# A change to a kernel

A Trainium2 kernel in Tile. Each change is traced through the code before it is run; then its result is given, and at the end why.

## The inputs

From the reference program:

~~~python
D_MODEL = 1024
BATCH = 1
SEQ = 512
DEPTH = 2
HEAD_DIM = 64
SB_HEADS = 6
RET_HEADS = 6
SB_WIDTH = SB_HEADS * HEAD_DIM
RET_WIDTH = RET_HEADS * HEAD_DIM
S5_WIDTH = D_MODEL - SB_WIDTH - RET_WIDTH
S5_GROUP_CH = 16
S5_GROUPS = S5_WIDTH // S5_GROUP_CH
S5_STATE = 64
D_MIX = SB_WIDTH + RET_WIDTH + S5_WIDTH
D_IN = 3 * SB_WIDTH + 4 * RET_WIDTH + S5_WIDTH
D_FF = ((8 * D_MODEL + 3 * 256 - 1) // (3 * 256)) * 256
CHUNK = 128
N_META = 16
PAD_FRONT = CHUNK - N_META
ROPE_BASE = 10000.0
RMS_EPS = 1e-6
kernel_name = "hymba_sb_retention_s5_hybrid"
_drawn_inputs = setup_inputs
def setup_inputs(seed: int = 0) -> dict:
    key = jax.random.key(seed)
    ks = jax.random.split(key, 24)
    f32 = jnp.float32
    def nrm(k, shape, scale):
        return scale * jax.random.normal(k, shape, f32)
    return {
        'x': nrm(ks[0], (BATCH, SEQ, D_MODEL), 1.0),
        'meta_tokens': nrm(ks[1], (N_META, D_MODEL), 1.0),
        'norm1_g': 1.0 + nrm(ks[2], (DEPTH, D_MODEL), 0.02),
        'w_in': nrm(ks[3], (DEPTH, D_MODEL, D_IN), D_MODEL ** -0.5),
        'sb_q_g': 1.0 + nrm(ks[4], (DEPTH, HEAD_DIM), 0.02),
        'sb_k_g': 1.0 + nrm(ks[5], (DEPTH, HEAD_DIM), 0.02),
        'ret_q_g': 1.0 + nrm(ks[6], (DEPTH, HEAD_DIM), 0.02),
        'ret_k_g': 1.0 + nrm(ks[7], (DEPTH, HEAD_DIM), 0.02),
        'ret_out_g': 1.0 + nrm(ks[8], (DEPTH, RET_WIDTH), 0.02),
        's5_lam_re': -0.5 + nrm(ks[9], (DEPTH, S5_GROUPS, S5_STATE), 0.01),
        's5_lam_im': math.pi * jnp.arange(S5_STATE, dtype=f32) + nrm(ks[10], (DEPTH, S5_GROUPS, S5_STATE), 0.01),
        's5_log_dt': jax.random.uniform(ks[11], (DEPTH, S5_GROUPS), f32, math.log(1e-3), math.log(1e-1)),
        's5_b_re': nrm(ks[12], (DEPTH, S5_GROUPS, S5_STATE, S5_GROUP_CH), (2 * S5_GROUP_CH) ** -0.5),
        's5_b_im': nrm(ks[13], (DEPTH, S5_GROUPS, S5_STATE, S5_GROUP_CH), (2 * S5_GROUP_CH) ** -0.5),
        's5_c_re': nrm(ks[14], (DEPTH, S5_GROUPS, S5_GROUP_CH, S5_STATE), (2 * S5_STATE) ** -0.5),
        's5_c_im': nrm(ks[15], (DEPTH, S5_GROUPS, S5_GROUP_CH, S5_STATE), (2 * S5_STATE) ** -0.5),
        's5_d': nrm(ks[16], (DEPTH, S5_WIDTH), 1.0),
        's5_w_glu': nrm(ks[17], (DEPTH, S5_WIDTH, S5_WIDTH), S5_WIDTH ** -0.5),
        'w_out': nrm(ks[18], (DEPTH, D_MIX, D_MODEL), D_MIX ** -0.5),
        'norm2_g': 1.0 + nrm(ks[19], (DEPTH, D_MODEL), 0.02),
        'w_gate': nrm(ks[20], (DEPTH, D_MODEL, D_FF), D_MODEL ** -0.5),
        'w_up': nrm(ks[21], (DEPTH, D_MODEL, D_FF), D_MODEL ** -0.5),
        'w_down': nrm(ks[22], (DEPTH, D_FF, D_MODEL), D_FF ** -0.5),
    }
def setup_inputs(seed=0):
    import zlib
    import numpy as np
    out = dict(_drawn_inputs(seed))
    spreads = {}
    factors = {'sb_q_g': 8.0,
     'sb_k_g': 8.0,
     'ret_q_g': 5.453,
     'ret_k_g': 5.286,
     'ret_out_g': 5.764,
     's5_lam_re': 64.0,
     's5_lam_im': 30.096,
     's5_log_dt': 31.4,
     's5_b_re': 43.872,
     's5_b_im': 43.472,
     's5_c_re': 42.568,
     's5_c_im': 42.696,
     'norm2_g': 2.967}
    for name, (base, spread) in spreads.items():
        noise = np.random.default_rng([zlib.crc32(name.encode()), seed]).standard_normal(out[name].shape)
        drawn = base * np.exp(spread * noise) if base else spread * noise
        out[name] = jnp.asarray(drawn.astype(out[name].dtype))
    for name, factor in factors.items():
        out[name] = (out[name] * factor).astype(out[name].dtype)
    return out
~~~

## The kernel

This version passes the check below. Parts that the changes do not touch are left out, as marked.

~~~python
import math
from contextlib import ExitStack
import concourse.bass as bass
import concourse.tile as tile
from concourse import mybir
from concourse._compat import with_exitstack
F32 = mybir.dt.float32
F32R = mybir.dt.float32r
BF16 = mybir.dt.bfloat16
AF = mybir.ActivationFunctionType
ALU = mybir.AluOpType
PSUM = bass.MemoryType.PSUM
P = 128
NM = 16
S = 512
T = NM + S
DM = 1024
KD = DM // P
DFF = 2816
NF = DFF // P
HALF = T // 2
NT_SLOTS = 60
AHEAD = 4
WLAG = 1000
LEAD = 200
HOP = 200
DMA = 3500
TICKS = 6
BANKS = 5
GROUPS = 7
HOLD = (2, 0)
WENG = (1, 1, 0)
EPS = 1e-6
Q = 4
NCH = T // Q
C_SQ, C_SK, C_SV, C_RQ, C_RK, C_RV, C_RG, C_U = 0, 384, 768, 1152, 1536, 1920, 2304, 2688
LAYERS = 2
OUT_PARTS = (((0, 1, 2), (6, 7), (3, 4, 5)), ((6, 7), (0, 1, 2), (3, 4, 5)))
FF_PARTS = (8, 8, 6)
KT0 = [0, 128, 256, 384, 400]
G_A = [(0, 0, 272, 0), (1, 128, 272, 272), (2, 256, 272, 416)]
G_B1 = [(0, 272, 528, 0), (1, 272, 528, 256)]
G_B2 = [(2, 272, 528, 0), (3, 384, 528, 256), (4, 512, 528, 400)]
def width(g):
    return g[-1][3] + g[-1][2] - g[-1][1]
PROJ = ("000111uu222333344445555", "uu000333311122244445555")
def proj_order(l):
    o, seen = [], {}
    for c in PROJ[l]:
        i = seen[c] = seen.get(c, -1) + 1
        if c == "u":
            o.append(("u", i))
        elif c in "012":
            o.append((("sq", "sk", "sv")[i], int(c)))
        else:
            o.append((("rq", "rk", "rv", "rg")[i], int(c) - 3))
    return o
def mlp_order():
    o, f0, late = [], 0, []
    for nf in FF_PARTS:
        for f in range(f0, f0 + nf):
            o += [("gate", f, f0, nf), ("up", f, f0, nf)]
            if f == f0:
                o += late
        late = [("down", m, f0, nf) for m in range(KD)]
        f0 += nf
    return o + late
COL = {"sq": C_SQ, "sk": C_SK, "sv": C_SV, "rq": C_RQ, "rk": C_RK, "rv": C_RV, "rg": C_RG, "u": C_U}
@with_exitstack
def hybrid_kernel(ctx, tc, A, out, dbg=None):
    nc = tc.nc
    busy = {"PE": 0.0, "V": 0.0, "SC": 0.0, "G": 0.0}
    now = [None]
    def spend(key, ns):
        t = now[0]
        start = max(busy[key], busy["PE"])
        if t:
            if key != t[3]:
                t[3], t[4] = key, t[1]
            start = max(start, t[4])
            t[1] = max(t[1], start + ns + HOP)
        busy[key] = start + ns
    class Timed:
        def __init__(self, eng, key, fixed, each):
            self.eng, self.key, self.fixed, self.each = eng, key, fixed, each
        def __getattr__(self, name):
            f = getattr(self.eng, name)
            def issue(*a, **k):
                o = k.get("out", a[0] if a else None)
                n = 1
                for d in o.shape[1:]:
                    n *= d
                spend(self.key, self.fixed + self.each * n)
                return f(*a, **k)
            return issue
    V = Timed(nc.vector, "V", 70, 1.05)
    SC = Timed(nc.scalar, "SC", 180, 0.7)
    G = Timed(nc.gpsimd, "G", 110, 2.1)
    def mm(out, lhsT, rhs, start, stop, more=False):
        n = out.shape[-1] / 2.4
        spend("PE", 2 * max(107.0, 2 * n) if rhs.dtype == F32 else max(107.0, n) + 3)
        nc.tensor.matmul(out, lhsT=lhsT, rhs=rhs, start=start, stop=stop, skip_group_check=more)
    class TE:
        @staticmethod
        def transpose(*a):
            spend("PE", 110)
            nc.tensor.transpose(*a)
    cp = ctx.enter_context(tc.tile_pool(name="cp", bufs=1))
    hp = ctx.enter_context(tc.tile_pool(name="hp", bufs=1))
    tp = ctx.enter_context(tc.tile_pool(name="tp", bufs=NT_SLOTS))
    gp = ctx.enter_context(tc.tile_pool(name="gp", bufs=6))
    vp = ctx.enter_context(tc.tile_pool(name="vp", bufs=2))
    wr = ctx.enter_context(tc.tile_pool(name="wr", bufs=2))
    wh = ctx.enter_context(tc.tile_pool(name="wh", bufs=3))
    wl = ctx.enter_context(tc.tile_pool(name="wl", bufs=3))
    mx = ctx.enter_context(tc.tile_pool(name="mx", bufs=8, space=PSUM))
    nc.scalar.preload_act_table_set("natural_log_exp_and_others")
    uid = [0]
    def nm(s):
        uid[0] += 1
        return f"{s}_{uid[0]}"
    def tt(s="t"):
        return tp.tile([P, T], F32, tag="t", name=nm(s))
    def bank(s="b"):
        return mx.tile([P, 512], F32, tag="mx", name=nm(s))
    tasks = []
    def spawn(gen, at=0.0):
        tasks.append([gen, at, None, None, 0.0])
    free = {"bank": BANKS, "group": GROUPS}
    def take(what, n):
        if free[what] < n:
            yield lambda: free[what] >= n
        free[what] -= n
    def banks(n):
        yield from take("bank", n)
    def freed(n, what="bank"):
        free[what] += n
    def tick(most=TICKS):
        done = 0
        for t in list(tasks):
            if done < most and t[1] <= busy["PE"] + LEAD and (t[2] is None or t[2]()):
                tasks.remove(t)
                now[0] = t
                t[3] = None
                try:
                    t[2] = next(t[0])
                    tasks.append(t)
                except StopIteration:
                    pass
                now[0] = None
                done += 1
        return done
    def drain(until=None):
        while tasks and not (until and until()):
            if not tick():
                later = [t[1] for t in tasks if t[2] is None or t[2]()]
                if not later:
                    raise RuntimeError("nothing can go on")
                busy["PE"] = max(busy["PE"], min(later) - LEAD)
    def R_(ap):
        return ap.bitcast(F32R)
    def dump(name, ap):
        if dbg is not None and name in dbg:
            nc.sync.dma_start(out=dbg[name], in_=ap)
    def const(shape, dt, name):
        return cp.tile(shape, dt, tag=name, name=name)
    ident = const([P, P], F32, "ident")
    G.memset(ident, 1.0)
    G.affine_select(out=ident, in_=ident, pattern=[[-1, P]], base=0, channel_multiplier=1,
                    compare_op=ALU.is_equal, fill=0.0)
    identb = const([P, P], BF16, "identb")
    V.tensor_copy(out=identb, in_=ident)
    masks = {}
    for name, g in (("A", G_A), ("B2", G_B2)):
        n = width(g)
        m = masks[n] = const([P, n], BF16, "mask" + name)
        G.memset(m, 0.0)
        for j, q0, q1, o0 in g:
            c = slice(o0, o0 + min(q1 - q0, P))
            G.affine_select(out=m[:, c], in_=m[:, c], pattern=[[1, c.stop - c.start]], base=q0 - KT0[j],
                            channel_multiplier=-1, compare_op=ALU.is_gt, fill=-1e30)
            if j == 4:
                G.affine_select(out=m[:, c], in_=m[:, c], pattern=[[0, c.stop - c.start]], base=KT0[4] - 4 * P,
                                channel_multiplier=1, compare_op=ALU.is_ge, fill=-1e30)
    keep = const([P, P], F32, "keep")
    G.memset(keep, 1.0)
    G.affine_select(out=keep, in_=keep, pattern=[[1, P]], base=0, channel_multiplier=-1,
                    compare_op=ALU.is_ge, fill=0.0)
    tri_f = tt("trif")
    G.memset(tri_f[:, :2 * P], -1.0)
    G.affine_select(out=tri_f[:, :P], in_=tri_f[:, :P], pattern=[[-1, P]], base=0, channel_multiplier=1,
                    compare_op=ALU.is_ge, fill=0.0)
    tri = const([P, P], F32R, "tri")
    V.tensor_copy(out=tri, in_=tri_f[:, :P])
    ones = const([P, P], F32R, "ones")
    V.tensor_copy(out=ones, in_=tri_f[:, P:2 * P])
    G.memset(tri_f[:, :P], 1.0 / DM)
    G.memset(tri_f[:, P:2 * P], 0.0)
    G.memset(tri_f[0:64, P:P + 64], 1.0 / 64)
    G.memset(tri_f[64:128, P + 64:2 * P], 1.0 / 64)
    meanw = const([P, P], F32R, "meanw")
    V.tensor_copy(out=meanw, in_=tri_f[:, :P])
    blk = const([P, P], F32, "blk")
    V.tensor_copy(out=blk, in_=tri_f[:, P:2 * P])
    bias = const([P, 2], F32, "bias")
    G.memset(bias[:, 0:1], EPS)
    G.memset(bias[:, 1:2], 1.0)
    epsb, oneb = bias[:, 0:1], bias[:, 1:2]
    cols = const([P, 98], F32, "cols")
    h = [hp.tile([P, T], F32, tag=f"h{k}", name=f"h{k}") for k in range(KD)]
    class Unit:
        def __init__(self, src, kt, c, lo_eng):
            self.src, self.kt, self.c, self.n, self.lo_eng = src, kt, c, kt * c, lo_eng
            self.r = wr.tile([P, 1024], F32, tag="wr", name=nm("wr"))
            self.a = self.b = None
        def load(self, i=0, pieces=1):
            k = slice(self.kt // pieces * i, self.kt // pieces * (i + 1))
            q = slice(self.c * k.start, self.c * k.stop)
            nc.sync.dma_start(out=self.r[:, q].rearrange("p (k c) -> p k c", c=self.c), in_=self.src[:, k, :])
            return q
        def split(self, q=None):
            if self.a is None:
                self.a = wh.tile([P, 1024], F32R, tag="wh", name=nm("wh"))
                self.b = wl.tile([P, 1024], F32R, tag="wl", name=nm("wl"))
            q = q or slice(0, self.n)
            r, a, b = self.r[:, q], self.a[:, q], self.b[:, q]
            SC.copy(out=a, in_=r)
            yield
            self.lo_eng.tensor_tensor(out=b, in0=r, in1=a.bitcast(F32), op=ALU.subtract)
        def start(self):
            self.parts = self.split()
            spawn(self.drive(), busy["PE"] + WLAG)
        def drive(self):
            yield
            for _ in self.parts:
                yield
        def use(self):
            for _ in self.parts:
                pass
            return tuple(t[:, :self.n].rearrange("p (k c) -> p k c", c=self.c) for t in (self.a, self.b))
    plan, units = [], []
    for l in range(LAYERS):
        for i, (n, p) in enumerate(proj_order(l)):
            plan.append((A["w_in"][l, COL[n] // P + p], KD, P, G if plan and WENG[i % len(WENG)] else V))
        for ks in OUT_PARTS[l]:
            for m in range(KD // 2):
                plan.append((A["w_out"][l, m, :, ks[0]:ks[0] + len(ks), :], len(ks), 2 * P, G if m % 2 else V))
        for kind, i, f0, nf in mlp_order():
            if kind == "down":
                plan.append((A["w_down"][l, i, :, f0:f0 + nf, :], nf, P, V))
            else:
                plan.append((A["w_gate" if kind == "gate" else "w_up"][l, i], KD, P, V))
    used, splits = [0], [0]
    def weight():
        i = used[0]
        used[0] += 1
        while len(units) < min(i + AHEAD, len(plan)):
            units.append(Unit(*plan[len(units)]))
            units[-1].load()
        while splits[0] < min(i + AHEAD - 1, len(plan)):
            units[splits[0]].start()
            splits[0] += 1
        w = units[i].use()
        units[i] = None
        return w
    def open_ps(nt, s="pj"):
        return [bank(s), bank(s)] if nt == T else [bank(s)]
    def spans(nt):
        return [(0, HALF), (HALF, HALF)] if nt == T else [(0, nt)]
    def mm3(ps, w, x, c0=0, nt=T, first=True, last=True, ticks=TICKS):
        a, b = w
        xh, xl = x
        kt = len(xh)
        for k in range(kt):
            for i, (wt, xt) in enumerate(((a, xh), (a, xl), (b, xh))):
                for p, (c, n) in zip(ps, spans(nt)):
                    mm(p[:, :n], lhsT=wt[:, k, :], rhs=xt[k][:, c0 + c:c0 + c + n],
                       start=first and k == 0 and i == 0, stop=last and k == kt - 1 and i == 2)
                tick(ticks)
    def split(src, n=T, lo_eng=None):
        a, b = tt("hi"), tt("lo")
        SC.copy(out=R_(a[:, :n]), in_=src[:, :n])
        (lo_eng or V).tensor_tensor(out=R_(b[:, :n]), in0=src[:, :n], in1=a[:, :n], op=ALU.subtract)
        return R_(a), R_(b)
    def slow_split(src, n=T, lo_eng=None):
        a, b = tt("hi"), tt("lo")
        SC.copy(out=R_(a[:, :n]), in_=src[:, :n])
        yield
        (lo_eng or V).tensor_tensor(out=R_(b[:, :n]), in0=src[:, :n], in1=a[:, :n], op=ALU.subtract)
        yield
        return R_(a), R_(b)
    def rs_from(ps, dst, c0, n):
        SC.activation(dst[:, c0:c0 + n], ps, AF.Ln, bias=epsb)
    def rs_exp(dst):
        SC.activation(dst, dst, AF.Exp, scale=-0.5)
    class Norm:
        def __init__(self, l, gcol):
            self.xh, self.xl = [], []
            self.rr, self.col = tt("R"), gcol + 8 * l
            self.acc = [tt("acc"), tt("acc")]
        def parts(self, k):
            a, b = tt("xh"), tt("xl")
            g = cols[:, self.col + k:self.col + k + 1]
            SC.activation(R_(a), h[k], AF.Copy, scale=g)
            V.scalar_tensor_tensor(out=R_(b), in0=h[k], scalar=g, in1=a, op0=ALU.mult, op1=ALU.subtract)
            self.xh.append(R_(a))
            self.xl.append(R_(b))
        def square(self, k):
            a, e = self.acc[k % 2], (G, V)[k % 2]
            if k < 2:
                SC.activation(a, h[k], AF.Square)
            else:
                s = tt("sq")
                SC.activation(s, h[k], AF.Square)
                e.tensor_tensor(out=a, in0=a, in1=s, op=ALU.add)
            if k == KD - 1:
                a, b = self.acc
                V.tensor_tensor(out=a, in0=a, in1=b, op=ALU.add)
                self.acc = split(a)
        def finish(self):
            a, b = self.acc
            for i in range(2):
                ps = bank("nps")
                c = slice(HALF * i, HALF * i + HALF)
                mm(ps[:, :HALF], lhsT=meanw, rhs=a[:, c], start=True, stop=False)
                mm(ps[:, :HALF], lhsT=meanw, rhs=b[:, c], start=False, stop=True)
                rs_from(ps[:, :HALF], self.rr, HALF * i, HALF)
            rs_exp(self.rr)
        @property
        def x(self):
            return self.xh, self.xl
    def headnorm(t, gcol):
        s = tt("hsq")
        SC.activation(s, t, AF.Square)
        yield
        yield from banks(2)
        pss = []
        for i in range(2):
            ps = bank("hps")
            mm(ps[:, :HALF], lhsT=blk, rhs=s[:, HALF * i:HALF * i + HALF], start=True, stop=True)
            pss.append(ps)
        yield
        for i, ps in enumerate(pss):
            rs_from(ps[:, :HALF], s, HALF * i, HALF)
        rs_exp(s)
        yield
        freed(2)
        V.scalar_tensor_tensor(out=t, in0=t, scalar=cols[:, gcol:gcol + 1], in1=s, op0=ALU.mult, op1=ALU.mult)
        yield
    def sigmoid(dst, src, scale):
        SC.activation(dst, src, AF.Exp, scale=-scale)
        SC.activation(dst, dst, AF.Ln, bias=oneb)
        SC.activation(dst, dst, AF.Exp, scale=-1.0)
    def s5_scalars():
        W = 16
        w = cp.tile([P, 13 * W], F32, tag="s5w", name="s5w")
        dt, x, th, kf, t1, t2, den, fr, fi, sn, cs, q2, pw = (w[:, W * i:W * i + W] for i in range(13))
        big = cp.tile([P, 25 * W], F32, tag="s5p", name="s5p")
        cu, su, mg, ar, ai = (big[:, 5 * W * i:5 * W * i + 5 * W] for i in range(5))
        e = V
        def mul(o, a, b):
            e.tensor_tensor(out=o, in0=a, in1=b, op=ALU.mult)
        def add(o, a, b):
            e.tensor_tensor(out=o, in0=a, in1=b, op=ALU.add)
        def sub(o, a, b):
            e.tensor_tensor(out=o, in0=a, in1=b, op=ALU.subtract)
        def aff(o, a, m, c):
            e.tensor_scalar(out=o, in0=a, scalar1=m, scalar2=c, op0=ALU.mult, op1=ALU.add)
# ... lines 369 to 374 left out
        MAGIC = 12582912.0
# ... lines 376 to 399 left out
        def cmul(o, a, b):
            mul(t1, m_(cu, a), m_(cu, b))
            mul(t2, m_(su, a), m_(su, b))
            sub(m_(cu, o), t1, t2)
            mul(t1, m_(cu, a), m_(su, b))
            mul(t2, m_(su, a), m_(cu, b))
            add(m_(su, o), t1, t2)
            mul(m_(mg, o), m_(mg, a), m_(mg, b))
# ... lines 408 to 415 left out
        V.reciprocal(out=den, in_=den)
# ... lines 417 to 427 left out
    def s5_params(l, engines, scal, par):
        def on(eng):
            return (lambda o, a, b, op=op: eng.tensor_tensor(out=o, in0=a, in1=b, op=op)
                    for op in (ALU.mult, ALU.add, ALU.subtract))
# ... lines 432 to 435 left out
        nc.sync.dma_start(out=braw[:, :512], in_=A["bc"][l])
        now[0][1] = max(now[0][1], busy["PE"]) + DMA
        yield
        def v3(a):
            return a.rearrange("p (t c) -> p t c", c=16)
        def bc(a):
            return a.rearrange("p (t o) -> p t o", o=1).to_broadcast([P, 8, 16])
        def powers(m0, n):
            return (t.rearrange("p (m l t) -> p l t m", l=LAYERS, t=8)[:, l, :, m0:m0 + n, None].to_broadcast([P, 8, n, 16])
                    for t in (ar, ai))
        def wide(a, n):
            return a[:, :, None, :].to_broadcast([P, 8, n, 16])
        def v4(a, n):
            return a[:, :P * n].rearrange("p (t m c) -> p t m c", m=n, c=16)
# ... lines 450 to 461 left out
        def inputs(ri):
# ... lines 463 to 466 left out
            for hf in range(2):
                G.memset(ws[hf], 0.0)
            mul(v4(x1, Q), wide(bbi if ri else bbr, Q), pr)
            mul(v4(x2, Q), wide(bbr if ri else bbi, Q), pi)
            yield
            for q in range(2):
                r = slice(64 * q, 64 * q + 64)
                for hf in range(2):
                    o = ws[hf][r, :512].rearrange("p (m c) -> p m c", c=32)[:, :, 16 * q:16 * q + 16]
                    a, b = (x[r, 256 * hf:256 * hf + 256].rearrange("p (m c) -> p m c", c=16) for x in (x1, x2))
                    (add if ri else sub)(o, a, b)
            yield
            for hf in range(2):
                yield from banks(1)
                ps = bank("wps")
                for t in range(4):
                    TE.transpose(ps[:, P * t:P * t + P], ws[hf][:, P * t:P * t + P], ident)
# ... lines 484 to 486 left out
                yield
                freed(1)
            over.append("inputs")
        def outputs():
            c_r, c_i = v3(braw[:, 2 * P:3 * P]), v3(braw[:, 3 * P:4 * P])
            for hf in range(2):
                for ri in range(2):
                    gg[ri, hf] = gp.tile([P, 640], F32, tag="g", name=nm("gg"))
                    G.memset(gg[ri, hf], 0.0)
            for ri in range(2):
                mul, add, sub = on(engines[ri])
                pr, pi = powers(0, 5)
                x1, x2 = (gp.tile([P, 640], F32, tag="g", name=nm("gx")) for _ in range(2))
                mul(v4(x1, 5), wide(c_r, 5), pi if ri else pr)
                mul(v4(x2, 5), wide(c_i, 5), pr if ri else pi)
                yield
                for q in range(2):
                    r = slice(64 * q, 64 * q + 64)
                    for hf in range(2):
                        o = gg[ri, hf][r, :].rearrange("p (m c) -> p m c", c=32)[:, :, 16 * q:16 * q + 16]
                        a, b = (x[r, 320 * hf:320 * hf + 320].rearrange("p (m c) -> p m c", c=16) for x in (x1, x2))
                        if ri:
                            V.scalar_tensor_tensor(out=o, in0=a, scalar=-1.0, in1=b, op0=ALU.mult, op1=ALU.subtract)
                        else:
                            sub(o, a, b)
                yield
# ... lines 513 to 520 left out
            for hf in range(2):
                yield from banks(1)
                ps = bank("kps")
                for t in range(4):
                    for ri in range(2):
                        mm(ps[0:32, P * t:P * t + P], lhsT=bbd[ri][:, 32 * (4 * hf + t):32 * (4 * hf + t) + 32],
                           rhs=gg[ri, hf][:, 160 * t:160 * t + P], start=ri == 0, stop=ri == 1)
                tz[hf] = tt("tz")
# ... lines 529 to 534 left out
                yield
                freed(1)
            over.append("outputs")
        def phasors(hf):
            eng = engines[hf]
# ... lines 540 to 544 left out
            st = cp.tile([P, 16], F32, tag=f"st{hf}", name=nm("st"))
            sr, si = st[:, 0:4], st[:, 4:8]
            ua, ub = st[:, 8:12], st[:, 12:16]
            eng.tensor_copy(out=sr, in_=m_(cu, 4)[:, 4 * hf:4 * hf + 4])
            eng.tensor_copy(out=si, in_=m_(su, 4)[:, 4 * hf:4 * hf + 4])
# ... lines 550 to 568 left out
            ph[hf] = (pr, pi)
            over.append("phasors")
        yield
        rho = cp.tile([P, 8], F32, tag="rho", name=nm("rho"))
# ... lines 573 to 575 left out
        yield lambda: len(over) == 5
        par.append((we, gg, tz, ph, rho))
    def s5_mix(l, u, par, ys):
        we, gg, tz, ph, rho = par
        n3 = lambda t: t.rearrange("p (t n) -> p t n", n=NCH)
        for hf in range(2):
            ut = u[hf]
            uc = tt("uc")
            for t in range(4):
                for j in range(Q):
                    (SC.copy if (t + j) % 2 else V.tensor_copy)(
                        out=n3(uc)[32 * (3 - j):32 * (3 - j) + 32, t, :],
                        in_=ut[32 * t:32 * t + 32, :].rearrange("p (n q) -> p n q", q=Q)[:, :, j])
# ... lines 589 to 591 left out
            for b in range(2):
                yield from banks(2)
                es = []
                for ri in range(2):
                    ps = bank("es")
                    for t in range(2):
                        mm(ps[:, NCH * t:NCH * t + NCH], lhsT=we[ri, hf][:, P * (2 * b + t):P * (2 * b + t) + P],
                           rhs=n3(uc)[:, 2 * b + t, :], start=True, stop=True)
                    es.append(ps)
                yield
                c = slice(HALF * b, HALF * b + HALF)
                er, ei = es[0][:, :HALF], es[1][:, :HALF]
                V.tensor_tensor(out=fr[:, c], in0=er, in1=pr[:, c], op=ALU.mult)
# ... lines 605 to 607 left out
                yield
                freed(2)
                G.tensor_tensor(out=fr[:, c], in0=fr[:, c], in1=y1[:, c], op=ALU.add)
                G.tensor_tensor(out=fi[:, c], in0=fi[:, c], in1=y2[:, c], op=ALU.subtract)
# ... lines 612 to 629 left out
            for b in range(2):
                yield from banks(1)
                ps = bank("yps")
                for t in range(2):
                    o, tq = NCH * t, 2 * b + t
                    mm(ps[:, o:o + NCH], lhsT=tz[hf][:, P * tq:P * tq + P], rhs=n3(uc)[:, tq, :], start=True, stop=False)
                    for ri, x in ((0, xr), (1, xi)):
                        mm(ps[:, o + 1:o + NCH], lhsT=gg[ri, hf][:, 160 * tq + 32:160 * tq + 160],
                           rhs=n3(x)[:, tq, 0:NCH - 1], start=False, stop=ri == 1)
                yield
                for t in range(2):
# ... lines 641 to 647 left out
                    yield
                freed(1)
            dump(f"ys{l}{hf}", y)
            y3 = tt("y3")
# ... lines 652 to 654 left out
            V.tensor_tensor(out=y3, in0=y3, in1=y, op=ALU.mult)
            V.tensor_scalar(out=y3, in0=y3, scalar1=-25.0, scalar2=None, op0=ALU.max)
            yield
            sigmoid(y3, y3, 2.0 * math.sqrt(2.0 / math.pi))
            yield
            V.tensor_tensor(out=y, in0=y, in1=y3, op=ALU.mult)
            ys.append(y)
            yield
    def s5_glu(l, ys, res):
# ... lines 664 to 668 left out
        for y in ys:
            x.append((yield from slow_split(y)))
        xh, xl = [a for a, _ in x], [b for _, b in x]
        for m in range(2):
            yield from banks(2)
            ps = open_ps(T)
            mm3(ps, tuple(a[:, :, P * m:P * m + P] for a in w), (xh, xl), ticks=0)
            yield
            g = tt("glu")
            for p, (c, n) in zip(ps, spans(T)):
                V.tensor_scalar(out=g[:, c:c + n], in0=p[:, :n], scalar1=-40.0, scalar2=None, op0=ALU.max)
            yield
            freed(2)
            sigmoid(g, g, 1.0)
            yield
            V.tensor_tensor(out=g, in0=g, in1=ys[m], op=ALU.mult)
            res.append(g)
            yield
    def sb_group(q, k, r, g, gi, place, hl, ws):
        n = width(g)
        yield from banks(1)
        zp = bank("z")
        m = masks.get(n)
        if m is not None:
            mm(zp[:, :n], lhsT=identb, rhs=m, start=True, stop=False)
        for j, q0, q1, o0 in g:
            mm(zp[:, o0:o0 + q1 - q0], lhsT=k[r, KT0[j]:KT0[j] + P], rhs=q[r, q0:q1],
               start=m is None and j == g[0][0], stop=j == g[-1][0], more=m is None)
        yield
        z = zp[:, :n]
# ... lines 699 to 703 left out
        s = tt("sp")
        V.scalar_tensor_tensor(out=s[:, :n], in0=z, scalar=0.0, in1=e[:, :n], op0=ALU.max, op1=ALU.add)
        yield
        hl[gi] = yield from slow_split(s, n, G)
        for part in range(2):
            mm(zp[:, :n], lhsT=tri, rhs=hl[gi][part][:, :n], start=False, stop=True, more=True)
        behind = [(j, q0, q1, o0, i) for j, q0, q1, o0 in g for i in place if i > j]
        if any(place[t[4]][0] not in hl for t in behind):
            yield lambda: all(place[t[4]][0] in hl for t in behind)
        for j, q0, q1, o0, i in behind:
            g1, o1, p0 = place[i]
            a = max(q0, p0)
            for part in range(2):
                mm(zp[:, o0 + a - q0:o0 + q1 - q0], lhsT=ones, rhs=hl[g1][part][:, o1 + a - p0:o1 + q1 - p0],
                   start=False, stop=True, more=True)
        yield
        SC.activation(e[:, :n], z, AF.Exp)
        yield
        freed(1)
        ws[gi] = yield from slow_split(e, n, G)
    def sb_head(q, k, v, hh, o):
        r = slice(64 * hh, 64 * hh + 64)
        def weights(groups):
            hl, ws = {}, {}
            place = {j: (gi, o0, q0) for gi, g in enumerate(groups) for j, q0, q1, o0 in g}
            for gi, g in enumerate(groups):
                spawn(sb_group(q, k, r, g, gi, place, hl, ws), now[0][1])
            return ws
        started = []
        sets = ((G_A,), (G_B2, G_B1))
        yield from take("group", len(sets[0]))
        started.append(weights(sets[0]))
        for groups in sets:
            ws = started[-1]
            if groups is sets[0]:
                yield from take("group", len(sets[1]))
                started.append(weights(sets[1]))
            yield lambda: len(ws) == len(groups)
            yield from banks(1)
            av = bank("av")
            todo = sorted(((gi, t) for gi, g in enumerate(groups) for t in g), key=lambda x: x[1][0])
            qa, qb = todo[0][1][1], todo[0][1][2]
            for n, (gi, (j, q0, q1, o0)) in enumerate(todo):
                for part in range(2):
                    mm(av[:, q0 - qa:q1 - qa], lhsT=v[:, j, hh, :], rhs=ws[gi][part][:, o0:o0 + q1 - q0],
                       start=n == 0 and part == 0, stop=n == len(todo) - 1 and part == 1)
            ws.clear()
            yield
            freed(len(groups), "group")
            lo = tt("avl")
            SC.copy(out=lo[0:64, :qb - qa], in_=av[64:128, :qb - qa])
            yield
            V.tensor_tensor(out=o[r, qa:qb], in0=lo[0:64, :qb - qa], in1=av[0:64, :qb - qa], op=ALU.add)
            yield
            freed(1)
    def vparts(vt):
        v = vp.tile([P, 1280], F32R, tag="v", name=nm("v"))
        v4 = v.rearrange("p (j h c) -> p j h c", h=2, c=P)
        for j0, nj in ((0, 4), (4, 1)):
            yield from banks(1)
            ps = bank("vps")
            for j in range(nj):
                TE.transpose(ps[:, P * j:P * j + P], vt[:, KT0[j0 + j]:KT0[j0 + j] + P], ident)
            yield
            pv = ps[:, :P * nj].rearrange("p (j h d) -> p j h d", h=2, d=64)
            for hh in range(2):
                SC.copy(out=v4[:, j0:j0 + nj, hh, 0:64], in_=pv[:, :, hh, :])
            yield
            for hh in range(2):
                V.tensor_tensor(out=v4[:, j0:j0 + nj, hh, 64:128], in0=pv[:, :, hh, :],
                                in1=v4[:, j0:j0 + nj, hh, 0:64].bitcast(F32), op=ALU.subtract)
            yield
            freed(1)
        return v4
    def rotate(t, p, which):
        c, s, sw, m1 = tt("rc"), tt("rs"), tt("rsw"), tt("rm")
        nc.sync.dma_start(out=c, in_=A["rope"][which, p, 0])
        nc.sync.dma_start(out=s, in_=A["rope"][which, p, 1])
        for b in range(4):
            nc.sync.dma_start(out=sw[32 * b:32 * b + 32, :], in_=t[32 * (b ^ 1):32 * (b ^ 1) + 32, :])
        now[0][1] += DMA
        G.tensor_tensor(out=m1, in0=t, in1=c, op=ALU.mult)
        yield
        V.tensor_tensor(out=sw, in0=sw, in1=s, op=ALU.mult)
        V.tensor_tensor(out=m1, in0=m1, in1=sw, op=ALU.add)
        yield
        return m1
    def ret_pair(l, p, q, k, vt, gate, res):
        v = gp.tile([P, 640], F32, tag="g", name=nm("rv"))
        kt = tt("kt")
        for src, dst in ((vt, v), (k, kt)):
            yield from banks(1)
            ps = bank("rtp")
            for j in range(4):
                TE.transpose(ps[:, P * j:P * j + P], src[:, P * j:P * j + P], ident)
            yield
            SC.copy(out=dst[:, :512], in_=ps)
            yield
            freed(1)
        yield from banks(1)
        ps = bank("rtp")
        TE.transpose(ps[:NM, :P], vt[:, 512:528], ident)
        yield
        SC.copy(out=v[:NM, 512:640], in_=ps[:NM, :P])
        yield
        freed(1)
        st = tt("st")
        G.memset(st, 0.0)
        yield from banks(1)
        ps = bank("kv")
        for j in range(4):
            mm(ps[:, P * j:P * j + P], lhsT=kt[:, P * j:P * j + P], rhs=v[:, P * j:P * j + P], start=True, stop=True)
        yield
        for hh in range(2):
            r, c = slice(64 * hh, 64 * hh + 64), 64 * hh
            SC.copy(out=st[r, c:c + 64], in_=ps[r, c:c + 64])
        yield
        for j in range(1, 4):
            for hh in range(2):
                r, c = slice(64 * hh, 64 * hh + 64), P * j + 64 * hh
                V.tensor_tensor(out=st[r, c:c + 64], in0=st[r, c - P:c - P + 64], in1=ps[r, c:c + 64], op=ALU.add)
        yield
        freed(1)
        scs = []
        for hh in range(2):
            r = slice(64 * hh, 64 * hh + 64)
            sc = tt("sc")
            yield from banks(2)
            ps, ps2 = bank("sc"), bank("sc")
            for j in range(4):
                mm(ps[:, P * j:P * j + P], lhsT=k[r, P * j:P * j + P], rhs=q[r, P * j:P * j + P], start=True, stop=True)
            mm(ps2[:NM, :NM], lhsT=k[r, 512:528], rhs=q[r, 512:528], start=True, stop=True)
            yield
            V.tensor_tensor(out=sc[:, :512].rearrange("p (j c) -> p j c", c=P), in0=ps.rearrange("p (j c) -> p j c", c=P),
                            in1=keep[:, None, :].to_broadcast([P, 4, P]), op=ALU.mult)
            V.tensor_tensor(out=sc[:NM, 512:528], in0=ps2[:NM, :NM], in1=keep[:NM, :NM], op=ALU.mult)
            scs.append(sc)
            yield
            freed(2)
        yield from banks(2)
        op, op2 = bank("ro"), bank("ro")
        for j in range(5):
            n = P if j < 4 else NM
            d = op[:, P * j:P * j + n] if j < 4 else op2[:, :n]
            for hh in range(2):
                r = slice(64 * hh, 64 * hh + 64)
                mm(d[r], lhsT=v[:n, P * j + 64 * hh:P * j + 64 * hh + 64], rhs=scs[hh][:n, P * j:P * j + n],
                   start=True, stop=j == 0)
            if j:
                mm(d, lhsT=st[:, P * (j - 1):P * j], rhs=q[:, P * j:P * j + n], start=False, stop=True)
            if j == 2:
                yield
        o = tt("o")
        SC.copy(out=o[:, :512], in_=op)
        SC.copy(out=o[:, 512:528], in_=op2[:, :NM])
        yield
        freed(2)
        yield from headnorm(o, 80 + 3 * l + p)
        yield lambda: gate() is not None
        rg = gate()
        s = tt("sg")
        V.tensor_scalar(out=s, in0=rg, scalar1=-40.0, scalar2=None, op0=ALU.max)
        yield
        sigmoid(s, s, 1.0)
        yield
        G.tensor_tensor(out=s, in0=s, in1=rg, op=ALU.mult)
        yield
        V.tensor_tensor(out=o, in0=o, in1=s, op=ALU.mult)
        dump(f"ro{l}{p}", o)
        yield
        res.append(o)
    def load_h(k):
        nc.sync.dma_start(out=h[k], in_=A["h0"][k])
        if k == 0:
            nc.sync.dma_start(out=cols, in_=A["cols"])
            u = Unit(*plan[0])
            u.parts = ()
            for i in range(4):
                for _ in u.split(u.load(i, 4)):
                    pass
            units.append(u)
        elif k == 4:
            u = Unit(*plan[1])
            u.load()
            u.parts = u.split()
            units.append(u)
            u.use()
            splits[0] = 2
    nrm = Norm(0, 48)
    for k in range(KD):
        load_h(k)
        nrm.parts(k)
    for i in (90, 96):
        G.tensor_scalar(out=cols[:, i:i + 2], in0=cols[:, i:i + 2], scalar1=0.125, scalar2=None, op0=ALU.mult)
    for k in range(KD):
        nrm.square(k)
    par = []
    def first_params():
        yield
        scal.extend(s5_scalars())
        yield
        yield from s5_params(0, (V, G), scal, par)
    scal = []
    spawn(first_params())
    for l in range(LAYERS):
        got = {}
        mix = [None] * 8
        def proj(n, p):
            w = weight()
            ps = open_ps(T)
            mm3(ps, w, nrm.x)
            return ps
        def scaled(n, ps):
            t = tt(n)
            for b, (c, m) in zip(ps, spans(T)):
                V.tensor_tensor(out=t[:, c:c + m], in0=b[:, :m], in1=nrm.rr[:, c:c + m], op=ALU.mult)
            return t
        def after(n, p, t, l=l, got=got):
            yield
            if n in ("sq", "sk"):
                yield from headnorm(t, (90 if n == "sq" else 92) + l)
            elif n in ("rq", "rk"):
                yield from headnorm(t, (94 if n == "rq" else 96) + l)
                t = yield from rotate(t, p, 0 if n == "rq" else 1)
            elif n == "sv":
                yield lambda: p < 2 or (("done", p - 2, 0) in got and ("done", p - 2, 1) in got)
                t = yield from vparts(t)
            got[n, p] = t
        def sb_lane(hh, l=l, got=got, mix=mix):
            for p in range(3):
                yield lambda: all((n, p) in got for n in ("sq", "sk", "sv"))
                if ("sbo", p) not in got:
                    got["sbo", p] = tt("sbo")
                yield from sb_head(got["sq", p], got["sk", p], got["sv", p], hh, got["sbo", p])
                got["done", p, hh] = True
                if ("done", p, 1 - hh) in got:
                    dump(f"sb{l}{p}", got["sbo", p])
                    mix[p] = yield from slow_split(got["sbo", p])
        def ret_lane(l=l, got=got, mix=mix):
            for p in range(3):
                yield lambda: all((n, p) in got for n in ("rq", "rk", "rv"))
                res = []
                yield from ret_pair(l, p, got["rq", p], got["rk", p], got["rv", p], lambda: got.get(("rg", p)), res)
                mix[3 + p] = yield from slow_split(res[0])
        def s5_lane(l=l, got=got, mix=mix, par=par):
            yield lambda: ("u", 1) in got and bool(par)
            ys, so = [], []
            yield from s5_mix(l, [got["u", 0], got["u", 1]], par[0], ys)
            yield from s5_glu(l, ys, so)
            dump(f"so{l}", so[0])
            for i in range(2):
                mix[6 + i] = yield from slow_split(so[i])
        spawn(s5_lane())
        spawn(sb_lane(0))
        spawn(sb_lane(1))
        spawn(ret_lane())
        held = []
        for i, (n, p) in enumerate(proj_order(l)):
            held.append((n, p, proj(n, p)))
            if i == HOLD[l]:
                nrm.finish()
            if i >= HOLD[l]:
                for n, p, ps in held:
                    spawn(after(n, p, scaled(n, ps)), busy["V"])
                held = []
        last = l == LAYERS - 1
        c0, nt = (NM, S) if last else (0, T)
        def into_h(m, ps):
            for p, (c, n) in zip(ps, spans(nt)):
                d = h[m][:, c0 + c:c0 + c + n]
                V.tensor_tensor(out=d, in0=d, in1=p[:, :n], op=ALU.add)
# ... lines 975 to 992 left out
        mh, ml, gate = {}, {}, None
        for n, (kind, i, f0, nf) in enumerate(mlp_order()):
            w = weight()
            ps = open_ps(nt)
# ... lines 997 to 1015 left out
            for t, ps in ((a, gate), (b, ps)):
                for p, (c, m) in zip(ps, spans(nt)):
                    V.tensor_tensor(out=t[:, c:c + m], in0=p[:, :m], in1=rr[:, c0 + c:c0 + c + m], op=ALU.mult)
            s = tt("si")[:, :nt]
# ... lines 1020 to 1028 left out
    for m in range(KD):
        nc.sync.dma_start(out=out[m], in_=h[m][:, NM:])
_INS = ['x', 'meta_tokens', 'norm1_g', 'w_in', 'sb_q_g', 'sb_k_g', 'ret_q_g', 'ret_k_g', 'ret_out_g',
        's5_lam_re', 's5_lam_im', 's5_log_dt', 's5_b_re', 's5_b_im', 's5_c_re', 's5_c_im', 's5_d', 's5_w_glu',
        'w_out', 'norm2_g', 'w_gate', 'w_up', 'w_down']
_OUTS = [((KD, P, S), 'float32')]
def rope_tables():
    import numpy as np
    pos = np.arange(T, dtype=np.float32)
    inv = (np.float32(10000.0) ** (-np.arange(32, dtype=np.float32) / np.float32(32))).astype(np.float32)
    ang = (pos[:, None] * inv[None, :]).astype(np.float32).astype(np.float64)
    cos, sin = np.cos(ang).astype(np.float32).T, np.sin(ang).astype(np.float32).T
    lg = np.log1p(-np.exp2(-5.0 - np.arange(6)))
    t = np.zeros((2, 3, 2, P, T), np.float32)
    for p in range(3):
        for hh in range(2):
            for w, sign in ((0, 1.0), (1, -1.0)):
                d = np.exp(sign * lg[2 * p + hh] * np.arange(T))
                for b in range(2):
                    r = slice(64 * hh + 32 * b, 64 * hh + 32 * b + 32)
                    t[w, p, 0, r] = cos * d
                    t[w, p, 1, r] = (sin if b else -sin) * d
    return t
def layout(inputs):
# ... lines 1053 to 1055 left out
    L = LAYERS
    def blocks(w, m=P):
        l, r, n = w.shape
        return c(w.reshape(l, r // P, P, n // m, m).transpose(0, 3, 2, 1, 4))
    def states(x):
        return x.reshape(2, 8, 2, 64, 16).transpose(0, 2, 3, 1, 4).reshape(2, P, P)
    rows = [np.repeat(a["s5_log_dt"].reshape(16, 2), 64, axis=1), a["s5_lam_re"].reshape(16, P), a["s5_lam_im"].reshape(16, P),
            a["norm1_g"].reshape(16, P), a["norm2_g"].reshape(16, P), a["ret_out_g"].reshape(6, P), a["s5_d"].reshape(4, P)]
    rows += [np.tile(a[n], (1, 2)) for n in ("sb_q_g", "sb_k_g", "ret_q_g", "ret_k_g")]
# ... lines 1065 to 1074 left out
def kernel(**inputs):
# ... lines 1076 to 1079 left out
    from concourse.bass_utils import run_bass_kernel_spmd as _run
    nc = _bacc.Bacc("TRN2", target_bir_lowering=False, num_devices=1)
    arrays, args = {}, {}
    for name, a in layout(inputs).items():
        arrays[f"in_{name}_dram"] = a
        args[name] = nc.dram_tensor(f"in_{name}_dram", a.shape, _mybir.dt.from_np(a.dtype), kind="ExternalInput").ap()
    outs = []
    for i, (shape, dtype) in enumerate(_OUTS):
        dt = _mybir.dt.from_np(_np.dtype(dtype))
        outs.append(nc.dram_tensor(f"out_{i}_dram", shape, dt, kind="ExternalOutput").ap())
    with _tile.TileContext(nc, schedule_with_timeline_sim=True) as tc:
        hybrid_kernel(tc, args, outs[0])
    r = _run(nc, [arrays], core_ids=[0])
    return unlay(r.results[0]["out_0_dram"])
def unlay(o):
    import numpy as np
    return np.ascontiguousarray(np.asarray(o).reshape(DM, S).T)[None]
~~~

## The check

Each version is built for the chip and then run in the instruction-level simulator with its race detector on. The run must end, and the outputs must be finite and agree with the reference within bounds. A version can fail by a data race, a semaphore race, a deadlock, NaN or inf, wrong values, a read of memory that it has not written, or a refusal by the build. The simulator fills memory that was never written with NaN and refuses most reads of bytes that still belong to an earlier tile. Tile gives a tile its slot at its first write; tiles of one tag take their slots in the order in which the code first writes them, while other ready work may be reordered; a deadlock over slots is found when the kernel is built. The race detector takes semaphore waits and drains, with what follows from them, as order. Queue order serves between TensorE's matmuls and transposes, except in the row-tile case below; on another engine it does not order a compute instruction's write after an earlier compute instruction's read, whatever the distance. It also counts as data races, when nothing orders them, two engines on one PSUM bank and 32-partition quadrant, reads included; two matmuls from different row tiles of one tiling mode into one bank and quadrant; and two Pool instructions in which different Q7 cores both read or both write the same 16 partitions, the cores being counted from each operand's start partition. A wait on an engine's compute instruction covers its earlier compute instructions. Most reads of SBUF or PSUM bytes last written under another tensor's name are refused, padding included.

## Change 1, to the kernel above

~~~diff
--- before.py
+++ after.py
@@ -824,35 +824,35 @@
                 V.tensor_tensor(out=st[r, c:c + 64], in0=st[r, c - P:c - P + 64], in1=ps[r, c:c + 64], op=ALU.add)
         yield
         freed(1)
-        scs = []
-        for hh in range(2):
-            r = slice(64 * hh, 64 * hh + 64)
-            sc = tt("sc")
-            yield from banks(2)
-            ps, ps2 = bank("sc"), bank("sc")
-            for j in range(4):
-                mm(ps[:, P * j:P * j + P], lhsT=k[r, P * j:P * j + P], rhs=q[r, P * j:P * j + P], start=True, stop=True)
-            mm(ps2[:NM, :NM], lhsT=k[r, 512:528], rhs=q[r, 512:528], start=True, stop=True)
-            yield
-            V.tensor_tensor(out=sc[:, :512].rearrange("p (j c) -> p j c", c=P), in0=ps.rearrange("p (j c) -> p j c", c=P),
+        scs = [tt("sc"), tt("sc")]
+        yield from banks(3)
+        pss, ps2 = [bank("sc"), bank("sc")], bank("sc")
+        def score(hh, j):
+            r, n = slice(64 * hh, 64 * hh + 64), P if j < 4 else NM
+            c = slice(P * j, P * j + n)
+            mm(pss[hh][:, c] if j < 4 else ps2[:n, 64 * hh:64 * hh + n], lhsT=k[r, c], rhs=q[r, c], start=True, stop=True)
+        score(0, 4)
+        for j in range(4):
+            for hh in range(2):
+                score(hh, j)
+        score(1, 4)
+        yield
+        for hh, sc in enumerate(scs):
+            V.tensor_tensor(out=sc[:, :512].rearrange("p (j c) -> p j c", c=P), in0=pss[hh].rearrange("p (j c) -> p j c", c=P),
                             in1=keep[:, None, :].to_broadcast([P, 4, P]), op=ALU.mult)
-            V.tensor_tensor(out=sc[:NM, 512:528], in0=ps2[:NM, :NM], in1=keep[:NM, :NM], op=ALU.mult)
-            scs.append(sc)
-            yield
-            freed(2)
+            V.tensor_tensor(out=sc[:NM, 512:528], in0=ps2[:NM, 64 * hh:64 * hh + NM], in1=keep[:NM, :NM], op=ALU.mult)
+        yield
+        freed(3)
         yield from banks(2)
         op, op2 = bank("ro"), bank("ro")
-        for j in range(5):
-            n = P if j < 4 else NM
-            d = op[:, P * j:P * j + n] if j < 4 else op2[:, :n]
+        tiles = [(j, P if j < 4 else NM, op[:, P * j:P * j + P] if j < 4 else op2[:, :NM]) for j in range(5)]
+        for j, n, d in tiles:
             for hh in range(2):
-                r = slice(64 * hh, 64 * hh + 64)
-                mm(d[r], lhsT=v[:n, P * j + 64 * hh:P * j + 64 * hh + 64], rhs=scs[hh][:n, P * j:P * j + n],
-                   start=True, stop=j == 0)
-            if j:
-                mm(d, lhsT=st[:, P * (j - 1):P * j], rhs=q[:, P * j:P * j + n], start=False, stop=True)
-            if j == 2:
-                yield
+                mm(d[64 * hh:64 * hh + 64], lhsT=v[:n, P * j + 64 * hh:P * j + 64 * hh + 64],
+                   rhs=scs[hh][:n, P * j:P * j + n], start=j in (0, 4), stop=True, more=True)
+        yield
+        for j, n, d in tiles[1:]:
+            mm(d, lhsT=st[:, P * (j - 1):P * j], rhs=q[:, P * j:P * j + n], start=False, stop=True, more=True)
         o = tt("o")
         SC.copy(out=o[:, :512], in_=op)
         SC.copy(out=o[:, 512:528], in_=op2[:, :NM])
~~~

### Trace

1. The diff, hunk by hunk.
 - `scs = [tt("sc"), tt("sc")]`: both score tiles named at once, tag "t".
 - `banks(3)` once replaces `banks(2)` twice; `pss` has one bank per head and `ps2` is shared by both heads, tag "mx".
 - `score(hh, j)`: same K and Q slices, new issue order, the tails going to `ps2` columns 0..15 and 64..79.
 - The evacuation reads `pss[hh]` and `ps2[:NM, 64*hh:...]`; `freed(3)`.
 - Output: all `v` matmuls first with `start=j in (0, 4)`, one yield, then the four `st` matmuls with `start=False`. Both use `more=True`.

2. Score tiles. `tt("sc")` only names a tile; the slot comes at the first write, which is the `V.tensor_tensor` into `sc[:, :512]`, first for hh 0 and then for hh 1. That is the earlier order too. Both tiles were live together before, until the `v` matmuls. No extra slot of the 60 is held.

3. Bank accounting. Can `banks(3)` wait for ever? `free["bank"]` starts at 5. `take` tests and subtracts in one resumption, and `tick` evaluates the lambda immediately before `next`, so nothing is oversubscribed. `ret_pair` holds no bank at that point: `freed(1)` stands just above. Which tasks hold a bank while waiting on another bank holder? Only `sb_group`, at `yield lambda: all(place[t[4]][0] in hl ...)`. G_A needs only itself and G_B2 only itself; G_B1 needs G_B2. Two lanes make at most two waiting G_B1 groups, which leaves three banks, and G_B2 needs one. Those finish, so the count climbs back to 3. `ret_pair` then yields once while holding its three, with no dependence on anyone, and `freed(3)` matches. The task share stays at five of the eight slots, as before.

4. First writes under tag "mx": `ps2` by `score(0, 4)`, then `pss[0]` by `score(0, 0)`, then `pss[1]` by `score(1, 0)`. Earlier tenants of those slots are released by readers already emitted, so no cycle over slots arises here.

5. Score values. For j=0, hh=0: `c` = 0..127, `k[0:64, 0:128]` against `q[0:64, 0:128]` into `pss[0][:, 0:128]`. For j=2, hh=1: rows 64..127, columns 256..383 into `pss[1]`. For j=4: n=16, columns 512..527 into `ps2[:16, 64*hh:64*hh+16]`. All have `start=True`. Each clears the bits of its bank in its quadrants, but none accumulates afterwards and data bytes survive a clear. So `score(1, 4)` does not harm columns 0..15 of `ps2`. The reads take exactly the written ranges: 512 columns per head, and partitions 0..15 of the tails.

6. Row tiles. Head 0 contracts over partitions 0..63 and head 1 over 64..127, hence two row tiles. In the eight middle matmuls, head 0 writes only `pss[0]` and head 1 only `pss[1]`. These are different banks, so running side by side is allowed.

7. The shared tail bank. `score(0, 4)` from row tile 0 and `score(1, 4)` from row tile 64 both write `ps2`, quadrant 0. Is that the forbidden pair? Both have K=64 and M=16, so they share one tiling mode, roughly 64 rows by 32 columns. Back to back they would be the counted conflict; the Trainium skill's PSUM page says different row tiles of one mode in one bank and quadrant raise a collision. The issue order is (0,4), (0,0), (1,0), (0,1), (1,1), (0,2), (1,2), (0,3), (1,3), (1,4). The eight between have K=64 and M=128, a 64-by-128 mode.

8. Does that mode change order the two? The check names a conflict only for row tiles "of one tiling mode". The code itself depends on order across modes: `sb_group` writes `zp` with `identb` at K=128 and then accumulates `k[r, ...]` at K=64, with r=64..127 for the second head, then `tri` at K=128 again, all in one bank. With mode changes ordered, (0,4) precedes (1,0), which differs in mode, and (1,0) precedes (1,4), which differs again and sits in the same row tile. That chain separates the two tail writes. The Trainium skill's TensorE page also reports matmuls starting and finishing in program order. What remains open is whether M=16 is really given a narrower column tile for fp32, which no printed line shows. This is the chief risk.

9. Reads of the score banks. `V` reads `pss[0]` after head 0's writes; reading `ps2` involves both tail writers. Tile tracks a bank of one tensor between two engines, so the first read of `ps2` cannot run beside `score(1, 4)`. Each `V.tensor_tensor` has one PSUM input, with `keep` in SBUF, and writes SBUF: legal operands.

10. Accumulation in `op`, checked against the written bits. (j=0, hh=0), `start=True`, writes partitions 0..63, columns 0..127: clears quadrants 0 and 1 across the bank, then sets those columns. (j=0, hh=1) does the same for quadrants 2 and 3. (j=1, hh=0), `start=False`: columns 128..255 have clear bits, so it overwrites and sets them; hh=1 likewise. j=3 covers columns 384..511. No later `start=True` touches `op`, so nothing is lost. Stale bits from an earlier tenant are cleared by j=0 before any other write in that quadrant.

11. `op2`: j=4 has `start=True` for each half, clearing disjoint quadrants, contracting 16 rows of `v[:16, 512+64*hh:...]`, which `ret_pair` filled by `SC.copy(out=v[:NM, 512:640], ...)`. `scs[hh][:16, 512:528]` is written in step 5. The rows both start at partition 0, so no second row tile arises; the two halves are different column tiles in different quadrants.

12. Second pass: `tiles[1:]` gives j=1..4. For j=1, `st[:, 0:128]` with `q[:, 128:256]` adds to columns 128..255, where all four quadrants have set bits. For j=4, `st[:, 384:512]` with `q[:, 512:528]` adds into `op2`. These are the products the removed loop had, and j=0 correctly gets none. All these matmuls contract over 128 rows, apart from the tail's 16-row write in its own mode. The yield between passes lets other tasks issue matmuls, but into other banks, since both banks stay held until `freed(2)`.

13. Group flags. `stop=True` followed by further adds carries `more=True`, the form `sb_group` uses for `tri` and `ones`; the start-once form matches its unmasked G_B1 branch. `SC.copy` of `op` and `op2` follows all writers in the code. Dropped names `ps` and `r` have no later use in `ret_pair`.

14. Weighing. Values, bits and bank counts come out right. The riskiest new access is the second tail write into `ps2` from row tile 64. The line that separates it is the loop of M=128 `score(hh, j)` calls between the two tails, which changes the tiling mode. If that separation were not credited, a data race would be the first failure. The forecast is a pass.

Verdict before the run: it passes the check (chance of passing: 70 in 100).

### Result

The version failed with a data race.

~~~text
PsumBankConflict: PSUM bank conflict (core 0): PE WRITE(sc_341_2278) and the earlier PE WRITE(sc_341_2278) both use PSUM bank 3, partitions 0-31, and nothing orders them: the earlier instruction is PE instruction #1091 and engine PE is only synchronized with PE instructions through #1056. PSUM collision: two Tensor Engine matmuls from different row tiles (stationary operands at SBUF partitions 0 and 64, tiling mode 64x32) write the same PSUM bank quadrant (partitions 0-15 and 0-15) without ordering. The PE array runs different row tiles of one tiling mode concurrently; on trn2 this is NRT error 1004 (PSUM_COLLISION) at 4 or more fp32 columns per matmul and silently wrong sums at 1-2 columns.
Prior Instruction I-2279 :  PE Matmult out=[dt.float32@sc_341_2278_set:[[512, 16], [1, 16]]] in=[dt.float32@rm_249_1764_set+512:[[528, 64], [1, 16]], dt.float32@rm_265_1856_set+512:[[528, 64], [1, 16]]] start_tensor_calc=True stop_tensor_calc=True tile_size=(64, 32) tile_position=(0, 0) 
Current Instruction I-2288 :  PE Matmult out=[dt.float32@sc_341_2278_set+64:[[512, 16], [1, 16]]] in=[dt.float32@rm_249_1764_set+34304:[[528, 64], [1, 16]], dt.float32@rm_265_1856_set+34304:[[528, 64], [1, 16]]] start_tensor_calc=True stop_tensor_calc=True tile_size=(64, 32) tile_position=(64, 0)  update:S[PE_49]+=2
Current Instruction Traceback:
  File
~~~

## Trying a fix

Step 7 named this pair: instruction I-2279 is `score(0, 4)`, I-2288 is `score(1, 4)`, both 64x32, in bank 3, partitions 0-31. Step 8's chain through M=128 calls supplies no order that this check credits. Separate tail banks remove the shared bank without adding waits. The printed traceback is cut.

~~~diff
--- before.py
+++ after.py
@@ -826,10 +826,10 @@
         freed(1)
         scs = [tt("sc"), tt("sc")]
-        yield from banks(3)
-        pss, ps2 = [bank("sc"), bank("sc")], bank("sc")
+        yield from banks(4)
+        pss, ps2 = [bank("sc"), bank("sc")], [bank("sc"), bank("sc")]
         def score(hh, j):
             r, n = slice(64 * hh, 64 * hh + 64), P if j < 4 else NM
             c = slice(P * j, P * j + n)
-            mm(pss[hh][:, c] if j < 4 else ps2[:n, 64 * hh:64 * hh + n], lhsT=k[r, c], rhs=q[r, c], start=True, stop=True)
+            mm(pss[hh][:, c] if j < 4 else ps2[hh][:n, :n], lhsT=k[r, c], rhs=q[r, c], start=True, stop=True)
         score(0, 4)
         for j in range(4):
@@ -841,7 +841,7 @@
             V.tensor_tensor(out=sc[:, :512].rearrange("p (j c) -> p j c", c=P), in0=pss[hh].rearrange("p (j c) -> p j c", c=P),
                             in1=keep[:, None, :].to_broadcast([P, 4, P]), op=ALU.mult)
-            V.tensor_tensor(out=sc[:NM, 512:528], in0=ps2[:NM, 64 * hh:64 * hh + NM], in1=keep[:NM, :NM], op=ALU.mult)
-        yield
-        freed(3)
+            V.tensor_tensor(out=sc[:NM, 512:528], in0=ps2[hh][:NM, :NM], in1=keep[:NM, :NM], op=ALU.mult)
+        yield
+        freed(4)
         yield from banks(2)
         op, op2 = bank("ro"), bank("ro")
~~~

Each score bank now receives writes from one row tile only, so neither the tails nor the middle matmuls can collide. The new risk is `banks(4)` out of `BANKS = 5`: two waiting G_B1 groups can leave three, but their G_B2 groups need one each and finish, so the count recovers. `freed(4)` balances it, and the tasks still hold at most five slots. A later fault in the regrouped `op` matmuls remains possible but unlikely. Chance of passing: 84 in 100.

The patched version passed the check.

The run confirms that the message is gone with one tail bank per head; the patched version was not run on a chip. The patch cures the fault and keeps the interleaved scores. It gives up the shared tail bank. "Without adding waits" is not exact: `banks(4)` can hold `ret_pair` back until four banks are free. That the bank count recovers rests in part on left-out lines inside tasks that hold banks, such as 641 to 647; the passing run bears it out. Placing head 1's tail in another quadrant of `ps2` would be another place to mend, untested.

## Why change 1 failed

The check's own rule decides: queue order does not serve across row tiles, so two row tiles of one tiling mode need explicit order in one bank and quadrant, and separate columns do not help. Before the change each head had its own `ps2`. The Trainium skill's PSUM page confirms that the chip collides on unordered pairs; harm to these two on a chip is unclear and not run.

The trace in hindsight. Step 8 went wrong. Step 7 had found the right pair, bank, quadrant and mode, and 64 by 32 was exactly what the run printed. Step 8 then closed it with "That chain separates the two tail writes", assuming that a change of tiling mode gives order which passes on through the matmuls between.

Nothing printed grants that. The `sb_group` precedent does not fit, since its `identb`, `k[r, ...]` and `tri` matmuls into `zp` use one 64-row tile and full 128-row tiles, never two row tiles of one mode.

The in-order completion cited there does not make one matmul finish before another starts. The doubt step 8 left open, the column-tile width, was not the weak point: a wider tile would still have left both tails in one mode. Step 14 repeats the error of step 8 where it says that the loop of M=128 calls separates the second tail write. Step 3 miscounts: `ret_pair` yields twice, not once, while it holds its three banks. Neither yield waits on a condition, so its argument against a deadlock stands.

To carry over. When a change lets matmuls from two row tiles, such as heads at partitions 0 and 64, share a PSUM bank and quadrant, compare every pair of them with the same tile size. Each pair needs separate banks or quadrants, or an order made by waits or an explicit drain, such as the waits that Tile places around another engine's read of the bank between them. Matmuls of another tiling mode in between are not credited as order by this check.
